# A change to a kernel

A Trainium2 kernel in raw Bass. Each change is traced through the code before it is run; then its result is given, and at the end why.

## The inputs

From the reference program:

~~~python
D_MODEL = 1024
BATCH = 1
SEQ = 256
DEPTH = 1
MEM_LEN = 256
NSA_HEAD_DIM = 64
NSA_WIDTH = D_MODEL // 2
NSA_HEADS = NSA_WIDTH // NSA_HEAD_DIM
NSA_KV_GROUPS = 2
NSA_Q_PER_KV = NSA_HEADS // NSA_KV_GROUPS
CMP_BLOCK = 32
CMP_STRIDE = 16
CMP_HIDDEN = 2 * NSA_HEAD_DIM
SLC_BLOCK = 64
SLC_TOPN = 16
SLC_QBLOCK = 64
WIN = 512
WIN_QBLOCK = 128
FORCE_SCORE = 1e4
HG_DK = 128
HG_DV = HG_DK
HG_HEADS = (D_MODEL - NSA_WIDTH) // HG_DK
HG_CHUNK = 64
XA_HEADS = 4
XA_HEAD_DIM = D_MODEL // XA_HEADS
PEER_HEADS = 8
PEER_NKEYS = 128
PEER_N_EXPERTS = PEER_NKEYS * PEER_NKEYS
PEER_DKEY = 128
PEER_TOPK = 16
PEER_TOKEN_BLOCK = 128
IN_SPLITS = (NSA_WIDTH,) + (NSA_KV_GROUPS * NSA_HEAD_DIM,) * 6 + (NSA_HEADS * 3,) + (HG_HEADS * HG_DK, HG_HEADS * HG_DK, HG_HEADS * HG_DV, HG_HEADS * HG_DV)
IN_COLS = sum(IN_SPLITS)
LN_EPS = 1e-5
NEG_INF = -1e30
DEEPNORM_ALPHA = (2.0 * DEPTH) ** 0.25
DEEPNORM_BETA = (8.0 * DEPTH) ** -0.25
_drawn_inputs = setup_inputs
def setup_inputs(seed: int = 0) -> dict:
    key = jax.random.key(seed)
    ks = jax.random.split(key, 18)
    def nrm(k, shape, scale):
        return jax.random.normal(k, shape, jnp.float32) * scale
    D = D_MODEL
    return {
        'x': nrm(ks[0], (BATCH, SEQ, D), 1.0),
        'mem': nrm(ks[1], (BATCH, MEM_LEN, D), 1.0),
        'w_in': nrm(ks[2], (DEPTH, D, IN_COLS), D ** -0.5),
        'cmp_pos': nrm(ks[3], (DEPTH, 2, CMP_BLOCK, NSA_HEAD_DIM), 0.1),
        'cmp_w1': nrm(ks[4], (DEPTH, 2, CMP_BLOCK * NSA_HEAD_DIM, CMP_HIDDEN), (CMP_BLOCK * NSA_HEAD_DIM) ** -0.5),
        'cmp_w2': nrm(ks[5], (DEPTH, 2, CMP_HIDDEN, NSA_HEAD_DIM), CMP_HIDDEN ** -0.5),
        'hgrn_lb_logits': nrm(ks[6], (DEPTH + 1, HG_HEADS, HG_DK), 0.5),
        'hgrn_norm_w': 1.0 + nrm(ks[7], (DEPTH, HG_HEADS, HG_DV), 0.02),
        'w_out': nrm(ks[8], (DEPTH, D, D), D ** -0.5 * DEEPNORM_BETA),
        'xa_wq': nrm(ks[9], (DEPTH, D, D), D ** -0.5),
        'xa_wkv': nrm(ks[10], (DEPTH, D, 2 * D), D ** -0.5),
        'xa_wo': nrm(ks[11], (DEPTH, D, D), D ** -0.5 * DEEPNORM_BETA),
        'peer_wq': nrm(ks[12], (DEPTH, D, PEER_HEADS * PEER_DKEY), D ** -0.5),
        'peer_subkeys': nrm(ks[13], (DEPTH, PEER_HEADS, 2, PEER_NKEYS, PEER_DKEY // 2), (PEER_DKEY // 2) ** -0.5),
        'peer_down': nrm(ks[14], (DEPTH, PEER_N_EXPERTS, D), D ** -0.5),
        'peer_up': nrm(ks[15], (DEPTH, PEER_N_EXPERTS, D), DEEPNORM_BETA),
        'ln_g': 1.0 + nrm(ks[16], (DEPTH, 3, D), 0.02),
        'ln_b': nrm(ks[17], (DEPTH, 3, D), 0.02),
    }
def setup_inputs(seed=0):
    import zlib
    import numpy as np
    out = dict(_drawn_inputs(seed))
    spreads = {}
    factors = {'hgrn_norm_w': 3.239}
    for name, (base, spread) in spreads.items():
        noise = np.random.default_rng([zlib.crc32(name.encode()), seed]).standard_normal(out[name].shape)
        drawn = base * np.exp(spread * noise) if base else spread * noise
        out[name] = jnp.asarray(drawn.astype(out[name].dtype))
    for name, factor in factors.items():
        out[name] = (out[name] * factor).astype(out[name].dtype)
    return out
~~~

## The kernel

This version passes the check below. Parts that the changes do not touch are left out, as marked.

~~~python
import numpy as np
import concourse.bass as bass
import concourse.mybir as mybir
FP32 = mybir.dt.float32
F32R = mybir.dt.float32r
BF16 = mybir.dt.bfloat16
F16 = mybir.dt.float16
U32 = mybir.dt.uint32
U16 = mybir.dt.uint16
ACT = mybir.ActivationFunctionType
ALU = mybir.AluOpType
AX = mybir.AxisListType
P = 128
D = 1024
S = 256
NT = S // P
KD = D // P
HD = 64
NH = 8
G = 2
REP = NH // G
CB, CS = 32, 16
NC = (S - CB) // CS + 1
HH = 4
XH = 4
PH = 8
TOPK = 16
NK = 128
E_TILES = NK * NK // P
ALPHA = 2.0 ** 0.25
EPS = 1e-5
VG = 2 * P + 3 * NH
RUNS = [("kc", "T", 0, 1), ("vc", "T", 0, 1), ("ks", "T", 0, 1), ("kw", "T", 0, 1), ("q", "T", 0, 4),
# ... lines 34 to 36 left out
CROSS_TILES = [(0, 0), (1, 0), (0, 2), (0, 4), (0, 6), (1, 2), (1, 4), (1, 6)]
JOINT = 3
def plan():
    tiles, at, use = [], {}, 0
    for name, kind, i0, count in RUNS:
# ... lines 42 to 55 left out
                    m = min(per, KD - k)
                    tiles.append((name, kind, i, k, m, cols, k == 0, k + m == KD, use))
                    k += m
                use += NT
    return tiles, at, use
TILES, AT, USES = plan()
N1 = len(TILES)
DEPTH = 4
EARLY = 8
LAST = 4
RING = 5
GATE_SCALE = 2.0 ** 15
HALF = E_TILES // 2
TOK = 8
GROUPS = S // TOK
VECTOR_READS = ("wo", "xo")
def consumers():
    count, out = [0, 0], []
    for name, kind, i, k0, m, cols, first, last, use in TILES:
        if first:
            v = int(name in VECTOR_READS)
            for _ in range(1 if kind == "T" else NT):
                count[v] += 1
                out.append((v, count[v]))
    return out, count
TAKEN, TAKEN_ALL = consumers()
def banks():
    where = []
    for name, kind, i, k0, m, cols, first, last, use in TILES:
        if first:
            for t in range(1 if kind == "T" else NT):
                home = {("wo", 0): 2, ("wo", 1): 4, ("xo", 1): 4}.get((name, i))
                where.append((use + t) % 2 if home is None else home + t)
    before = [max((v for v in range(u) if where[v] == where[u]), default=None) for u in range(len(where))]
    return where, before
BANK, BEFORE = banks()
FIRST_HALVES = [n for n, (name, *_, last, use) in enumerate(TILES) if name in VECTOR_READS and last]
UNITS = []
for pair in range(REP // 2):
    UNITS += [(b, pair, t) for b in range(2) for t in range(NT)] + [(2, pair, 0)]
XU = len(UNITS)
# ... lines 97 to 99 left out
    def gemm(k):
        nonlocal n
        for _ in range(k):
            out.append(("gemm", n))
            if AT["hf"] <= n < AT["hf"] + HH:
                out.append(("decay", n - AT["hf"]))
            n += 1
    def bare(k):
        nonlocal n
        for _ in range(k):
            out.append(("bare", n))
            if AT["hf"] <= n < AT["hf"] + HH:
                out.append(("decay", n - AT["hf"]))
            n += 1
# ... lines 114 to 184 left out
ORDER = order()
DOWN, UP = N1, N1 + E_TILES
ALL = N1 + 2 * E_TILES
POOL_FROM, POOL_TO = N1 - 4, N1 + 24
DECODE = 8
def slot(n):
    return n % EARLY if n < N1 else (n - N1 + N1 % EARLY) % RING
def slots():
    held, count, before, arrived = {}, [0] * EARLY, [], []
    for n in range(ALL):
        q = slot(n)
        before.append(held.get(q))
        held[q] = n
        count[q] += 16 if n else 0
        arrived.append(count[q])
    return before, arrived
SLOT_BEFORE, ARRIVED = slots()
def table_order():
    out = []
    g = 0
    for j in range(E_TILES):
        out.append(("down", j))
        if j == 30:
# ... lines 208 to 227 left out
TABLE_ORDER = table_order()
class Steps:
    def __init__(self, engine, semaphore):
        self.engine, self.semaphore, self.count = engine, semaphore, 0
    def __call__(self, instruction):
        instruction.then_inc(self.semaphore, 1)
        self.count += 1
        return self.count
    def wait(self, count=None):
        self.engine.wait_ge(self.semaphore, self.count if count is None else count)
def build(nc, a):
    from contextlib import ExitStack
    ctx = ExitStack()
    with ctx:
        base = -(-nc.sbuf_base // 32) * 32
        place = {"at": base}
        def sb(name, shape, dt=FP32, at=None):
            size = int(np.prod(shape[1:])) * {FP32: 4, F32R: 4, BF16: 2, F16: 2, U32: 4}[dt]
            size = -(-size // 32) * 32
            where = place["at"] if at is None else at
            if at is None:
                place["at"] += size
            return nc.alloc_sbuf_tensor_at(name, shape, dt, offset=where)
        def ps(name, shape, dt=FP32):
            return ctx.enter_context(nc.psum_tensor(name, shape, dt))
        def sem(name):
            return ctx.enter_context(nc.semaphore(name))
        ident = sb("ident", [P, P])
        identb = sb("identb", [P, P], BF16)
# ... lines 257 to 260 left out
        hi = [sb(f"hi{i}", [P, D], F32R) for i in range(DEPTH)]
        raw, lo = [], []
        def raw_slot(i):
            at = place["at"]
            raw.append(sb(f"raw{i}", [P, D]))
            lo.append(sb(f"lo{i}", [P, D], F32R, at=at))
# ... lines 267 to 269 left out
        H = sb("H", [P, E_TILES, S])
# ... lines 271 to 339 left out
        x1 = sb("x1", [P, NT, D], at=w1_at)
        w2 = sb("w2", [P, 2, HD])
        pos = sb("pos", [P, 2, CB // 2])
        hx = sb("hx", [P, 2 * G * NC])
        hy = sb("hy", [P, 2 * G * NC])
        hz = sb("hz", [P, 2 * G * NC])
        kcmp = sb("kcmp", [P, NC])
        vcmp = sb("vcmp", [NC, P])
        probs = sb("probs", [P, 4 * S])
        probsT = sb("probsT", [P, 4 * S])
        neg_max = sb("neg_max", [P, 2, NH])
        row_max = sb("row_max", [P, NH])
        row_sum = sb("row_sum", [P, 2, NH])
        coef = sb("coef", [P, G * NT * 2])
        cmp_s = sb("cmp_s", [P, G * NT * 2, NC])
        p_hi = sb("p_hi", [P, 2, S], F32R)
        p_lo = sb("p_lo", [P, 2, S], F32R)
        causal = sb("causal", [P, P], BF16)
        cmp_mask = sb("cmp_mask", [P, NT * 2, NC])
# ... lines 359 to 362 left out
        QF = sb("QF", [P, HH, S])
        KB = sb("KB", [P, HH, S])
# ... lines 365 to 374 left out
        mv = sb("mv", [P, NT, 2])
# ... lines 376 to 384 left out
        psG = [ps(f"psG{i}", [P, 512]) for i in range(2)]
        psS = ps("psS", [P, 1024])
        psT = ps("psT", [P, 1024])
        psO = ps("psO", [P, 1024])
        psM = psO[:, 512:1024]
        bank = (psG[0][:], psG[1][:], psO[:, 0:512], psO[:, 512:1024], psS[:, 0:512], psS[:, 512:1024])
        raw_in = [sem(f"raw_in{i}") for i in range(EARLY)]
        hi_done, lo_done, lo_pool, tile_used = sem("hi_done"), sem("lo_done"), sem("lo_pool"), sem("tile_used")
        x_in = [sem(f"x_in{i}") for i in range(4)]
        first_in = [sem(f"first_in{i}") for i in range(2)]
        first_hi, first_lo = sem("first_hi"), sem("first_lo")
        mem_in, const_in, comp_in = sem("mem_in"), sem("const_in"), sem("comp_in")
        rec_in, xtok_in, subk_in, ln_in = sem("rec_in"), sem("xtok_in"), sem("subk_in"), sem("ln_in")
        shift_in, out_done = sem("shift_in"), sem("out_done")
        mask_in, w1_in, norm_in = sem("mask_in"), sem("w1_in"), sem("norm_in")
        split_hi, split_lo = sem("split_hi"), sem("split_lo")
        act_took, dve_took = sem("act_took"), sem("dve_took")
        took = (act_took, dve_took)
        blocks_ready, hidden_done, parts_ready, hidden_out, tanh_done, gelu_ready = (
# ... lines 404 to 421 left out
        cross_hi, cross_lo = sem("cross_hi"), sem("cross_lo")
# ... lines 423 to 432 left out
        def unit(u):
            b, pair, t = UNITS[u]
            return b, pair, t, REP if b < 2 else G * NT * 2, P * (t + 1) if b < 2 else NC
        TURNED = (1, 2, 4, 6, 8, 10)
        def pair_of(p):
            return (p_hi[:], p_lo[:]) if p == 0 else (o_hi[:, 2:4, :], o_lo[:, 2:4, :])
        def later_half(columns, L):
            return columns.rearrange("p (n b l) -> p n b l", b=2, l=L)[:, :, 1, :]
        def cross_half(h):
            return slice(h % 2 * 512, h % 2 * 512 + 512)
        @block.sync
        def _(sp):
            for i in range(4):
                part = slice(2 * i, 2 * i + 2)
                sp.dma_start(xT[:, part, :], a["xT"][:, part, :]).then_inc(x_in[i], 16)
                if i % 2 == 0:
                    half = slice(i * D // 4, (i + 2) * D // 4)
                    sp.dma_start(raw[0][:, half], a["w_stream"][0][:, half]).then_inc(first_in[i // 2], 16)
            for n in range(1, ALL):
                if SLOT_BEFORE[n] is not None:
                    sp.wait_ge(tile_used, SLOT_BEFORE[n] + 1)
                src = a["w_stream"][n] if n < DOWN else a["down"][n - DOWN] if n < UP else a["up"][n - UP]
                sp.dma_start(raw[slot(n)][:], src).then_inc(raw_in[slot(n)], 16)
                if 3 <= n < 7:
                    kv, part = (n - 3) // 2, slice((n - 3) % 2 * CB // 4, ((n - 3) % 2 + 1) * CB // 4)
                    sp.dma_start(w1[:, kv, part, :], a["w1"][:, kv, part, :]).then_inc(w1_in, 16)
                if n == 16:
                    sp.dma_start(memT[:], a["memT"]).then_inc(mem_in, 16)
            for t in range(NT):
                for c, ready in ((0, half_ready), (1, norm_ready)):
                    cols = slice(c * 512, (c + 1) * 512)
                    sp.wait_ge(ready, 2 * NT + t + 1)
                    sp.dma_start(a["out"][t * P:(t + 1) * P, cols], x2[:, t, cols]).then_inc(out_done, 16)
            sp.wait_ge(out_done, 16 * 2 * NT)
        @block.gpsimd
        def _(pool):
# ... lines 469 to 473 left out
            for dst, name in ((pos, "pos"), (w2, "w2")):
                pool.dma_start(dst[:], a[name]).then_inc(comp_in, 16)
            pool.wait_ge(act_took, 2)
            for g in range(G):
                for par in range(2):
# ... lines 479 to 492 left out
            for n in range(POOL_FROM, POOL_TO):
                pool.wait_ge(hi_done, n + 1)
                pool.tensor_tensor(lo[slot(n)][:], raw[slot(n)][:], hi[n % DEPTH][:].bitcast(FP32), ALU.subtract)\
                    .then_inc(lo_pool, 1)
# ... lines 497 to 500 left out
        def _(act):
            def split(n):
                act.wait_ge(raw_in[slot(n)], ARRIVED[n])
                if n >= DEPTH:
                    act.wait_ge(tile_used, n - DEPTH + 1)
                act.activation(hi[n % DEPTH][:], raw[slot(n)][:], ACT.Copy).then_inc(hi_done, 1)
            def take(n):
                name, kind, i, k0, m, cols, first, last, use = TILES[n]
# ... lines 509 to 511 left out
                if kind == "T":
                    src = psG[use % 2][:, 0:S]
                    if name == "hf":
                        act.activation(Fa[:, i * S:(i + 1) * S], src, ACT.Tanh, scale=0.5).then_inc(act_took, 1)
                        return
                    if name == "pq" and i == 0:
                        act.wait_ge(cross_turned, XH)
                    dst = {"kc": kvc[:, 0, :], "vc": kvc[:, 1, :], "ks": kT[0][:], "kw": kT[1][:],
                           "q": qT[:, i % REP, :], "hq": hq[:, i % HH, :], "mk": xk[:, i, :], "xq": xq[:, i, :],
                           "pq": qryT[:, i, :]}[name]
                    act.activation(dst, src, ACT.Copy).then_inc(act_took, 1)
                    return
                for t in range(NT):
# ... lines 525 to 527 left out
                    if name == "vg":
                        act.activation(vg[:, t, 0:2 * P], src[:, 0:2 * P], ACT.Copy)
                        act.activation(vg[:, t, 2 * P:VG], src[:, 2 * P:VG], ACT.Tanh, scale=0.5).then_inc(act_took, 1)
                    elif name == "hv":
                        act.activation(hv[:, t, :], src, ACT.Copy).then_inc(act_took, 1)
                    elif name == "hg":
                        act.activation(hg[:, t, :], src, ACT.Copy)
                        act.activation(hg_t[:, t, :], src, ACT.Tanh, scale=0.5).then_inc(act_took, 1)
                    else:
                        act.activation(xv[:, t, i * 512:(i + 1) * 512], src, ACT.Copy).then_inc(act_took, 1)
            def exp_unit(u):
                b, g, t, heads, keys = unit(u)
# ... lines 540 to 551 left out
            def take_probsT(u):
                b, g, t, heads, keys = unit(u)
                act.wait_ge(turned, u + 1)
                if u:
                    act.wait_ge(pv_done, u)
                if b == 2:
                    act.activation(probsT[0:NC, 0:heads * P], psT[0:NC, 0:heads * P], ACT.Copy).then_inc(probsT_ready, 1)
                else:
                    w = heads * P * (keys // P)
                    act.activation(probsT[:, 0:w], psT[:, 0:w], ACT.Copy).then_inc(probsT_ready, 1)
            def cross_exps(h):
                act.wait_ge(cross_max, h + 1)
                if h >= 2:
                    act.wait_ge(cross_turned, h - 1)
                else:
                    act.wait_ge(turned, XU)
                for t in range(NT):
                    at = h % 2 * 512 + t * S
                    last = act.activation(probs[:, at:at + S], psS[:, at:at + S], ACT.Exp,
                                          bias=neg_max[:, h % 2, t:t + 1], scale=(D // XH) ** -0.5,
                                          accum_out=row_sum[:, h % 2, t:t + 1])
                last.then_inc(cross_exp, 1)
            def cross_take(h):
                act.wait_ge(cross_turned, h + 1)
                if h >= 2:
                    act.wait_ge(cross_valued, h - 1)
                else:
                    act.wait_ge(pv_done, XU)
                act.activation(probsT[:, cross_half(h)], psT[:, 0:512], ACT.Copy).then_inc(cross_probsT, 1)
            for i in range(4):
                part = slice(2 * i, 2 * i + 2)
                act.wait_ge(x_in[i], 16)
                act.activation(o_hi[:, part, :], xT[:, part, :], ACT.Copy).then_inc(split_hi, 1)
                if i % 2 == 0:
                    half = slice(i * D // 4, (i + 2) * D // 4)
                    act.wait_ge(first_in[i // 2], 16)
                    act.activation(hi[0][:, half], raw[0][:, half], ACT.Copy)\
                        .then_inc((first_hi, hi_done)[i // 2], 1)
            for n in range(1, DEPTH):
                split(n)
            for what, i in ORDER:
                if what in ("gemm", "bare"):
                    take(i)
                    split(i + DEPTH)
                    if i == AT["hv"]:
                        act.wait_ge(mem_in, 16)
                        act.activation(b_hi[:], memT[:], ACT.Copy).then_inc(split_hi, 1)
                elif what == "blocks":
                    act.wait_ge(lb_max, 1)
                    act.activation(lb[:, 2:4, :], lb[:, 2:4, :], ACT.Exp).then_inc(lb_exp, 1)
                elif what == "hidden":
                    act.wait_ge(hidden_done, 1)
                    act.activation(parts[:], psM[:, 0:P], ACT.Copy).then_inc(parts_ready, 1)
                elif what == "gelu":
                    act.wait_ge(hidden_done, 2)
                    act.activation(hx[:], psM[:, P:P + 2 * G * NC], ACT.Copy).then_inc(hidden_out, 1)
                    act.wait_ge(hidden_out, 2)
                    act.activation(hy[:], hy[:], ACT.Tanh, scale=(2 / np.pi) ** 0.5).then_inc(tanh_done, 1)
                elif what == "compressed":
                    act.wait_ge(cmp_done, 1)
                    act.activation(kcmp[:], psM[:, 192:192 + NC], ACT.Copy)
                    act.activation(vcmp[:], psM[0:NC, 256:256 + P], ACT.Copy).then_inc(cmp_out, 1)
                elif what == "scores":
                    exp_unit(i)
# ... lines 616 to 627 left out
                elif what == "cross_values":
                    act.wait_ge(cross_valued, i + 1)
                    act.activation(b_hi[:, 2 * i:2 * i + 2, :], psO[:, cross_half(i)].rearrange("p (k c) -> p k c", c=S),
                                   ACT.Copy).then_inc(cross_hi, 1)
                elif what == "level" and i[0] == 8:
                    act.wait_ge(level_done, 17)
                    act.activation(att_off[:], psM, ACT.Copy).then_inc(off_ready, 1)
                elif what == "read_out":
                    act.wait_ge(read_done, i + 1)
                    act.activation(oh[:, i, :], psO[:, i * 512:(i + 1) * 512], ACT.Copy).then_inc(read_out_ready, 1)
                elif what == "route":
                    for u in range(i * NT, (i + 1) * NT):
# ... lines 640 to 646 left out
                elif what == "norm":
                    w, t = i
                    act.wait_ge(var_ready, 3 + w * NT + t)
                    act.activation(std[:, t, 0:1], mv[:, t, 1:2], ACT.Sqrt).then_inc(std_ready, 1)
                elif what == "turn":
                    t = i % 2
                    dst = o_hi if i < 4 else b_hi
                    for b in range(2) if i >= 2 else (1,):
                        act.wait_ge(turn_done, TURNED[i] + (b - 1 if i >= 2 else 0))
                        act.activation(dst[:, 4 * b:4 * b + 4, t * P:(t + 1) * P],
                                       (psO if i in (2, 4) else (psS, psT)[t])[:, b * 512:(b + 1) * 512].rearrange("p (k c) -> p k c", c=P),
                                       ACT.Copy).then_inc(turn_hi, 1)
            act.wait_ge(const_in, 16 * 5)
            act.activation(warm[:], ident[:, 0:8], ACT.Gelu)
            for what, j in TABLE_ORDER:
                if what == "down":
                    act.wait_ge(tile_used, DOWN + j + 1)
                    act.activation(H[:, j, :], psG[j % 2][:, 0:S], ACT.Gelu).then_inc(h_out, 1)
                    split(DOWN + j + DEPTH)
                elif what == "softmax":
                    act.wait_ge(shifted, 1)
                    act.activation(chosen_s[:], chosen_s[:], ACT.Exp).then_inc(gate_exp, 1)
                elif what == "index":
                    act.wait_ge(index_done, 3)
                    act.activation(g_hi[:], psO[:, 2 * S:3 * S], ACT.Copy, scale=GATE_SCALE).then_inc(index_out, 1)
                    for q in range(3):
                        act.activation((i1T, i2T, gT)[q][:], psO[:, q * S:(q + 1) * S], ACT.Copy,
# ... lines 674 to 688 left out
        def _(dve):
            step = Steps(dve, dve_step)
            def rest(n):
                if POOL_FROM <= n < POOL_TO or n >= ALL:
                    return
                dve.wait_ge(hi_done, n + 1)
                dve.tensor_tensor(lo[slot(n)][:], raw[slot(n)][:], hi[n % DEPTH][:].bitcast(FP32), ALU.subtract)\
                    .then_inc(lo_done, 1)
# ... lines 697 to 714 left out
            def variance(t, st, m, eps=EPS):
                dve.bn_aggr(m[:, t, :], st[:, t, :, :].rearrange("p c s -> p (c s)")).then_inc(dve_step, 1)
                step.count += 1
                step.wait()
                dve.tensor_scalar(m[:, t, 1:2], m[:, t, 1:2], eps, None, ALU.add).then_inc(var_ready, 1)
            def normalize(w, t, z, m, sd, rs, gb):
                dve.wait_ge(ln_in, 32 * (w + 1))
                for half, ready in ((slice(0, D // 2), half_ready), (slice(D // 2, D), norm_ready)):
                    step(dve.scalar_tensor_tensor(out=z[:, half], in0=z[:, half], scalar=m[:, t, 0:1], in1=gb[:, 0, half],
                                                  op0=ALU.subtract, op1=ALU.mult))
                    if ready is half_ready:
                        dve.wait_ge(std_ready, 3 + w * NT + t)
                        step(dve.reciprocal(rs[:, t, 0:1], sd[:, t, 0:1]))
                    step.wait()
                    dve.scalar_tensor_tensor(out=z[:, half], in0=z[:, half], scalar=rs[:, t, 0:1], in1=gb[:, 1, half],
                                             op0=ALU.mult, op1=ALU.add).then_inc(ready, 1)
            def max_unit(u):
                b, g, t, heads, keys = unit(u)
                dve.wait_ge(s_done, u + 1)
                if b == 2:
# ... lines 735 to 743 left out
                    dve.tensor_tensor(cmp_s[:], cmp_s[:], row_max[:].unsqueeze(2).broadcast_to([P, heads, NC]),
                                      ALU.subtract).then_inc(max_done, 1)
                    return
                step(dve.tensor_reduce(row_max[:, 0:heads],
# ... lines 748 to 751 left out
            def cross_maxima(h):
                dve.wait_ge(cross_scored, h + 1)
                step(dve.tensor_reduce(row_max[:, 0:NT], psS[:, cross_half(h)].rearrange("p (t n) -> p t n", n=S),
                                       AX.X, ALU.max))
                step.wait()
                dve.tensor_scalar(neg_max[:, h % 2, 0:NT], row_max[:, 0:NT], -(D // XH) ** -0.5, None, ALU.mult)\
                    .then_inc(cross_max, 1)
            def cross_weigh(h):
                dve.wait_ge(cross_exp, h + 1)
                step(dve.reciprocal(coef[:, 0:NT], row_sum[:, h % 2, 0:NT]))
                step.wait()
                both = probs[:, cross_half(h)].rearrange("p (t n) -> p t n", n=S)
                dve.tensor_tensor(both, both, coef[:, 0:NT].unsqueeze(2).broadcast_to([P, NT, S]), ALU.mult)\
                    .then_inc(cross_weighed, 1)
# ... lines 766 to 790 left out
            def gather(p):
                dve.wait_ge(pair_hi, p + 1)
                high, low = pair_of(p)
                dve.tensor_tensor(low, psO[:, 0:512].rearrange("p (j n) -> p j n", n=S), high.bitcast(FP32), ALU.subtract)\
                    .then_inc(pair_lo, 1)
            def lower_bound():
# ... lines 797 to 799 left out
                dve.tensor_tensor(lb[:, 2:4, :], lb[:, 0:2, :], lb[:, 4, :].unsqueeze(1).broadcast_to([P, 2, HH]),
                                  ALU.subtract).then_inc(lb_max, 1)
                dve.wait_ge(lb_exp, 1)
                step(dve.tensor_tensor(lb[:, 4, :], lb[:, 2, :], lb[:, 3, :], ALU.add))
                step.wait()
                step(dve.reciprocal(lb[:, 5, :], lb[:, 4, :]))
                step.wait()
                step(dve.tensor_tensor(lb[:, 6, :], lb[:, 2, :], lb[:, 5, :], ALU.mult))
                step.wait()
                step(dve.tensor_scalar(lb[:, 5, :], lb[:, 6, :], -0.5, 0.5, ALU.mult, ALU.add))
                step.wait()
                step(dve.tensor_tensor(lb[:, 7, :], lb[:, 6, :], lb[:, 5, :], ALU.add))
                step.wait()
            for i in range(4):
                part = slice(2 * i, 2 * i + 2)
                dve.wait_ge(split_hi, i + 1)
                dve.tensor_tensor(o_lo[:, part, :], xT[:, part, :], o_hi[:, part, :].bitcast(FP32), ALU.subtract)\
                    .then_inc(split_lo, 1)
                if i % 2 == 0:
                    half = slice(i * D // 4, (i + 2) * D // 4)
                    dve.wait_ge((first_hi, hi_done)[i // 2], 1)
                    dve.tensor_tensor(lo[0][:, half], raw[0][:, half], hi[0][:, half].bitcast(FP32), ALU.subtract)\
                        .then_inc((first_lo, lo_done)[i // 2], 1)
            for n in range(1, DEPTH):
                rest(n)
            LOWEST = -3.0e38
            def route(h):
                lists = [(t, c) for t in range(NT) for c in range(2)]
                score = {(t, c): route_s[:, t * PH + h, c * NK:(c + 1) * NK] for t, c in lists}
                found, taken = {}, {}
                dve.wait_ge(score_out, NT * (h + 1))
                for t, c in lists:
                    found[t, c] = step(dve.max(unit_m[:, t, c, 0:8], score[t, c]))
                for t, c in lists:
                    step.wait(found[t, c])
                    taken[t, c] = step(dve.match_replace(unit_w[:, t, c, :], unit_m[:, t, c, 0:8], score[t, c], LOWEST))
                for t, c in lists:
                    step(dve.max_index(ranked_i[:, t * PH + h, c, 0:8], unit_m[:, t, c, 0:8], score[t, c]))
                for t, c in lists:
                    step.wait(taken[t, c])
                    found[t, c] = step(dve.max(unit_m[:, t, c, 8:16], unit_w[:, t, c, :]))
                for t, c in lists:
                    step.wait(found[t, c])
                    step(dve.max_index(ranked_i[:, t * PH + h, c, 8:16], unit_m[:, t, c, 8:16], unit_w[:, t, c, :]))
                summed = [step(dve.tensor_tensor(unit_c[:, t], unit_m[:, t, 0, :].unsqueeze(2).broadcast_to([P, TOPK, TOPK]),
                                                 unit_m[:, t, 1, :].unsqueeze(1).broadcast_to([P, TOPK, TOPK]), ALU.add))
                          for t in range(NT)]
                cand = [unit_c[:, t].rearrange("p a b -> p (a b)") for t in range(NT)]
                best = [chosen_s[:, t * PH + h, :] for t in range(NT)]
                at = [picked_p[:, (t * PH + h) * TOPK:(t * PH + h + 1) * TOPK] for t in range(NT)]
                for t in range(NT):
                    step.wait(summed[t])
                    found[t] = step(dve.max(best[t][:, 0:8], cand[t]))
                for t in range(NT):
                    step.wait(found[t])
                    taken[t] = step(dve.match_replace(unit_v[:, t, :], best[t][:, 0:8], cand[t], LOWEST))
                for t in range(NT):
                    step(dve.max_index(at[t][:, 0:8], best[t][:, 0:8], cand[t]))
                for t in range(NT):
                    step.wait(taken[t])
                    found[t] = step(dve.max(best[t][:, 8:16], unit_v[:, t, :]))
                for t in range(NT):
                    step.wait(found[t])
                    step(dve.max_index(at[t][:, 8:16], best[t][:, 8:16], unit_v[:, t, :]))
            for what, i in ORDER:
                if what == "gemm":
# ... lines 866 to 868 left out
                    if i == AT["hq"]:
                        dve.wait_ge(act_took, TAKEN[TILES[AT["vg"]][8] + 1][1])
                        step(dve.tensor_scalar(gate[:], vg[:, :, 2 * P:VG], 1.0, 0.5, ALU.add, ALU.mult))
                elif what == "blocks":
# ... lines 873 to 911 left out
                elif what == "silu":
                    dve.wait_ge(norm_in, 16)
                    dve.wait_ge(act_took, TAKEN[TILES[AT["hg"]][8] + i][1])
                    step(dve.scalar_tensor_tensor(out=hg[:, i, :], in0=hg_t[:, i, :], scalar=1.0, in1=hg[:, i, :],
                                                  op0=ALU.add, op1=ALU.mult))
# ... lines 917 to 941 left out
                elif what == "level" and i[0] < 8:
# ... lines 943 to 956 left out
                    else:
                        L = 1 << (j - 1)
# ... lines 959 to 964 left out
                    if t == 1 and j >= 1:
                        L = 1 << (j - 1)
# ... lines 967 to 1044 left out
            def gate_weights():
                dve.wait_ge(gate_exp, 1)
                step(dve.tensor_reduce(gate_z[:], chosen_s[:], AX.X, ALU.add))
                step.wait()
                step(dve.reciprocal(gate_z[:], gate_z[:]))
                step.wait()
                dve.tensor_tensor(chosen_s[:], chosen_s[:], gate_z[:].unsqueeze(2).broadcast_to([P, PH * NT, TOPK]),
                                  ALU.mult).then_inc(gate_ready, 1)
# ... lines 1053 to 1058 left out
                def pairs(x, n):
                    return x[:, t0:t0 + TOK].rearrange("p (k b) -> p k b", b=2).unsqueeze(2)\
                        .broadcast_to([P, TOK // 2, n, 2])
                def columns(c0, n):
                    return iota[:, c0:c0 + n, :].unsqueeze(1).broadcast_to([P, TOK // 2, n, 2])
# ... lines 1064 to 1068 left out
            def apply_gates(g):
                half, t0, s = g // GROUPS, g % GROUPS * TOK, g % 2
                if g % GROUPS == 0:
                    dve.wait_ge(h_out, (half + 1) * HALF)
                dve.wait_ge(gates_done, g + 1)
                h = H[:, half * HALF:(half + 1) * HALF, t0:t0 + TOK]
                dve.tensor_tensor(h, psO[:, s * 512:(s + 1) * 512].rearrange("p (k j) -> p j k", k=TOK), h, ALU.mult)\
                    .then_inc(gated, 1)
# ... lines 1077 to 1114 left out
        def _(pe):
            def three(out, hi_l, lo_l, hi_r, lo_r, start, stop):
                pe.matmul(out, hi_l, hi_r, start=start, stop=False)
                pe.matmul(out, hi_l, lo_r, start=False, stop=False)
                return pe.matmul(out, lo_l, hi_r, start=False, stop=stop)
            def lo_wait(n):
                if POOL_FROM <= n < POOL_TO:
                    pe.wait_ge(lo_pool, n - POOL_FROM + 1)
                else:
                    pe.wait_ge(lo_done, n + 1 if n < POOL_FROM else n + 1 - (POOL_TO - POOL_FROM))
            def gemm(n):
                name, kind, i, k0, m, cols, first, last, use = TILES[n]
                act_hi_t, act_lo_t = (b_hi, b_lo) if name in ("mk", "mv", "xo", "pq") else (o_hi, o_lo)
                if n:
                    lo_wait(n)
                if name == "mk" and i == 0:
                    pe.wait_ge(split_lo, 5)
                turned_in = 0
                if name == "wo" and i == 0 and k0 < 4:
                    pe.wait_ge(pair_lo, k0 // 2 + 1)
                if name in ("xq", "pq") and i == 0 or name == "wo" and (i, k0) == (0, 4):
                    turned_in = TURNED[2 * ("wo", "xq", "pq").index(name) + 1]
                if name == "xo" and i == 0:
                    pe.wait_ge(cross_lo, k0 // 2 + 1)
                if first:
                    for u in range(use, use + (1 if kind == "T" else NT)):
                        if BEFORE[u] is not None:
                            v, count = TAKEN[BEFORE[u]]
                            pe.wait_ge(took[v], count)
                    if BANK[use] == 2:
                        pe.wait_ge(read_out_ready, NT)
                    if BANK[use] == 4:
                        if name == "wo":
                            pe.wait_ge(turn_lo, TURNED[1])
                        else:
                            pe.wait_ge(cross_exp, XH)
                s = n % DEPTH
                if kind == "T":
                    wh = hi[s][:].rearrange("p (k c) -> p k c", c=P)
                    wl = lo[slot(n)][:].rearrange("p (k c) -> p k c", c=P)
                    for k in range(KD):
                        if turned_in and k % 4 == 0:
                            pe.wait_ge(turn_lo, turned_in - 1 + k // 4)
                        if n == 0 and k % 4 == 0:
                            pe.wait_ge((first_lo, lo_done)[k // 4], 1)
                        if n == 0 and k % 2 == 0:
                            pe.wait_ge(split_lo, k // 2 + 1)
                        mm = three(psG[use % 2][:, 0:S], wh[:, k, :], wl[:, k, :], act_hi_t[:, k, :],
                                   act_lo_t[:, k, :], k == 0, k == KD - 1)
                else:
                    for t in range(NT):
                        if turned_in:
                            pe.wait_ge(turn_lo, t + 1)
                        for kk in range(m):
                            cut = slice(kk * cols, (kk + 1) * cols)
                            k = k0 + kk
                            left_hi, left_lo = (p_hi, p_lo) if name == "wo" and k < 2 else (act_hi_t, act_lo_t)
                            mm = three(bank[BANK[use + t]][:, 0:cols], left_hi[:, k, t * P:(t + 1) * P],
                                       left_lo[:, k, t * P:(t + 1) * P], hi[s][:, cut], lo[slot(n)][:, cut],
                                       k == 0, k == KD - 1)
                        if t == 0 and n in FIRST_HALVES:
                            mm.then_inc(first_half, 1)
                mm.then_inc(tile_used, 1)
# ... lines 1178 to 1193 left out
            def scores(u):
                b, g, t, heads, keys = unit(u)
                if u == 0:
                    pe.wait_ge(const_in, 16 * 5)
                    pe.wait_ge(act_took, TAKEN[TILES[AT["vg"]][8] + 1][1])
                if b == 2:
                    pe.wait_ge(cmp_out, 1)
# ... lines 1201 to 1257 left out
            def cross_scores(h):
                pe.wait_ge(act_took, TAKEN[TILES[AT["xq"] + 2 * h + 1][8]][1])
                if h >= 2:
                    pe.wait_ge(cross_exp, h - 1)
                else:
                    pe.wait_ge(turn_lo, TURNED[3])
                for t in range(NT):
                    at = h % 2 * 512 + t * S
                    for kk in range(2):
                        mm = pe.matmul(psS[:, at:at + S], xq[:, 2 * h + kk, t * P:(t + 1) * P],
                                       xk[:, 2 * h + kk, :], start=kk == 0, stop=kk == 1)
                mm.then_inc(cross_scored, 1)
            def cross_probs(h):
                pe.wait_ge(cross_weighed, h + 1)
                if h:
                    pe.wait_ge(cross_probsT, h)
                for t in range(NT):
                    for kb in range(2):
                        mm = pe.transpose(psT[:, (t * 2 + kb) * P:(t * 2 + kb + 1) * P],
                                          probs[:, h % 2 * 512 + t * S + kb * P:h % 2 * 512 + t * S + (kb + 1) * P],
                                          ident[:])
                mm.then_inc(cross_turned, 1)
            def cross_values(h):
                pe.wait_ge(cross_probsT, h + 1)
                if h >= 2:
                    pe.wait_ge(cross_lo, h - 1)
                turned_probs = probsT[:, cross_half(h)].rearrange("p (t k n) -> p t k n", t=NT, k=2)
                for d in range(2):
                    at = h % 2 * 512 + d * S
                    for kb in range(2):
                        mm = pe.matmul(psO[:, at:at + S].rearrange("p (t n) -> p t n", t=NT),
                                       xv[:, kb, (2 * h + d) * P:(2 * h + d + 1) * P], turned_probs[:, :, kb, :],
                                       start=kb == 0, stop=kb == 1)
                mm.then_inc(cross_valued, 1)
            for what, i in ORDER:
                if what in ("gemm", "bare"):
                    gemm(i)
                elif what == "joint":
                    joint(i)
                elif what == "hidden":
                    pe.wait_ge(blocks_ready, 1)
                    pe.wait_ge(w1_in, 16 * 4)
                    for m in range(CB // 4):
                        for q in range(4):
# ... lines 1302 to 1330 left out
                elif what == "level":
# ... lines 1332 to 1339 left out
                    for h in range(HH):
# ... lines 1341 to 1349 left out
                        else:
                            L = 1 << (j - 1)
# ... lines 1352 to 1367 left out
                elif what == "route":
                    if i == 0:
                        pe.wait_ge(subk_in, 48)
                        pe.wait_ge(cross_lo, XH)
                    pe.wait_ge(act_took, TAKEN[TILES[AT["pq"] + i][8]][1])
                    for u in range(i * NT, (i + 1) * NT):
                        if u >= 4:
# ... lines 1375 to 1379 left out
                elif what == "turn":
                    t = i % 2
                    if i < 2:
                        pe.wait_ge(rec_ready, i + 1)
                    if i == 0:
                        pe.wait_ge(exp_done, XU)
                        pe.wait_ge(probsT_ready, XU)
                    elif i in (2, 3):
                        pe.wait_ge(half_ready, i - 1)
                        pe.wait_ge(turn_lo, TURNED[i - 2])
                    elif i in (4, 5):
                        pe.wait_ge(half_ready, i - 1)
                        pe.wait_ge(cross_lo, XH)
                    for k in range(KD) if i >= 2 else range(KD // 2, KD):
                        if i >= 2 and k == KD // 2:
                            pe.wait_ge(norm_ready, i - 1)
                        if i < 2:
                            src = oh[:, t, k % 4 * P:(k % 4 + 1) * P]
                        else:
                            src = (x1, x2)[i // 2 - 1][:, t, k * P:(k + 1) * P]
                        mm = pe.transpose((psO if i in (2, 4) else (psS, psT)[t])[:, k * P:(k + 1) * P], src, ident[:])
                        if k % 4 == 3:
                            mm.then_inc(turn_done, 1)
            def down(j):
                n = DOWN + j
                lo_wait(n)
                if j >= 2:
                    pe.wait_ge(h_out, j - 1)
                wh = hi[n % DEPTH][:].rearrange("p (k c) -> p k c", c=P)
                wl = lo[slot(n)][:].rearrange("p (k c) -> p k c", c=P)
                for k in range(KD):
                    mm = three(psG[j % 2][:, 0:S], wh[:, k, :], wl[:, k, :], b_hi[:, k, :], b_lo[:, k, :],
                               k == 0, k == KD - 1)
                mm.then_inc(tile_used, 1)
            def gates(g):
                s = g % 2
                pe.wait_ge(one_ready, g + 1)
                if g == 0:
                    pe.wait_ge(index_out, 4)
                if g >= 2:
                    pe.wait_ge(gated, g - 1)
                out = psO[:, s * 512:(s + 1) * 512].rearrange("p (k j) -> p k j", k=TOK)
                for k in range(TOK):
                    pe.matmul(out[:, k, :], one2[s][:, k // 2, :, k % 2], one1_hi[s][:, k // 2, :, k % 2], start=True, stop=False)
                    mm = pe.matmul(out[:, k, :], one2[s][:, k // 2, :, k % 2], one1_lo[s][:, k // 2, :, k % 2], start=False, stop=True)
                mm.then_inc(gates_done, 1)
# ... lines 1426 to 1472 left out
def tile_of(w):
    return w.reshape(KD, P, P).transpose(1, 0, 2).reshape(P, D)
# ... lines 1475 to 1478 left out
    wo = np.concatenate([w_out[:512].reshape(G, REP, HD, D).transpose(1, 0, 2, 3).reshape(512, D), w_out[512:]])
# ... lines 1480 to 1483 left out
    for n, (name, kind, i, k0, m, cols, first, last, use) in enumerate(TILES):
# ... lines 1485 to 1507 left out
def kernel(x, mem, w_in, cmp_pos, cmp_w1, cmp_w2, hgrn_lb_logits, hgrn_norm_w, w_out,
# ... lines 1509 to 1535 left out
    aps = {k: nc.dram_tensor(f"in_{k}", v.shape, mybir.dt.from_np(v.dtype), kind="ExternalInput").ap()
           for k, v in arrays.items()}
    aps["out"] = nc.dram_tensor("out_x", (S, D), FP32, kind="ExternalOutput").ap()
# ... lines 1539 to 1542 left out
~~~

## The check

Each version is built for the chip and then run in the instruction-level simulator with its race detector on. The run must end, and the outputs must be finite and agree with the reference within bounds. A version can fail by a data race, a semaphore race, a deadlock, NaN or inf, wrong values, a read of memory that it has not written, or a refusal by the build. The simulator fills memory that was never written with NaN and refuses most reads of bytes that still belong to an earlier tile.

## Change 1, to the kernel above

~~~diff
--- before.py
+++ after.py
@@ -62,6 +62,7 @@
 N1 = len(TILES)
 DEPTH = 4
 EARLY = 8
+FIRST, WARM = 2, 28
 LAST = 4
 RING = 5
 GATE_SCALE = 2.0 ** 15
@@ -195,7 +196,7 @@
         q = slot(n)
         before.append(held.get(q))
         held[q] = n
-        count[q] += 16 if n else 0
+        count[q] += 16 if n >= FIRST else 0
         arrived.append(count[q])
     return before, arrived
 SLOT_BEFORE, ARRIVED = slots()
@@ -346,6 +347,7 @@
         kcmp = sb("kcmp", [P, NC])
         vcmp = sb("vcmp", [NC, P])
         probs = sb("probs", [P, 4 * S])
+        warm_in = sb("warm_in", [P, S], BF16, at=place["at"])
         probsT = sb("probsT", [P, 4 * S])
         neg_max = sb("neg_max", [P, 2, NH])
         row_max = sb("row_max", [P, NH])
@@ -391,7 +393,8 @@
         raw_in = [sem(f"raw_in{i}") for i in range(EARLY)]
         hi_done, lo_done, lo_pool, tile_used = sem("hi_done"), sem("lo_done"), sem("lo_pool"), sem("tile_used")
         x_in = [sem(f"x_in{i}") for i in range(4)]
-        first_in = [sem(f"first_in{i}") for i in range(2)]
+        first_in = [sem(f"first_in{i}") for i in range(2 * FIRST)]
+        warm_ready = sem("warm_ready")
         first_hi, first_lo = sem("first_hi"), sem("first_lo")
         mem_in, const_in, comp_in = sem("mem_in"), sem("const_in"), sem("comp_in")
         rec_in, xtok_in, subk_in, ln_in = sem("rec_in"), sem("xtok_in"), sem("subk_in"), sem("ln_in")
@@ -448,7 +451,11 @@
                 if i % 2 == 0:
                     half = slice(i * D // 4, (i + 2) * D // 4)
                     sp.dma_start(raw[0][:, half], a["w_stream"][0][:, half]).then_inc(first_in[i // 2], 16)
-            for n in range(1, ALL):
+            for n in range(1, FIRST):
+                for c in range(2):
+                    half = slice(c * D // 2, (c + 1) * D // 2)
+                    sp.dma_start(raw[n][:, half], a["w_stream"][n][:, half]).then_inc(first_in[2 * n + c], 16)
+            for n in range(FIRST, ALL):
                 if SLOT_BEFORE[n] is not None:
                     sp.wait_ge(tile_used, SLOT_BEFORE[n] + 1)
                 src = a["w_stream"][n] if n < DOWN else a["down"][n - DOWN] if n < UP else a["up"][n - UP]
@@ -587,7 +594,12 @@
                     act.wait_ge(first_in[i // 2], 16)
                     act.activation(hi[0][:, half], raw[0][:, half], ACT.Copy)\
                         .then_inc((first_hi, hi_done)[i // 2], 1)
-            for n in range(1, DEPTH):
+            for n in range(1, FIRST):
+                for c in range(2):
+                    half = slice(c * D // 2, (c + 1) * D // 2)
+                    act.wait_ge(first_in[2 * n + c], 16)
+                    act.activation(hi[n][:, half], raw[n][:, half], ACT.Copy).then_inc((first_hi, hi_done)[c], 1)
+            for n in range(FIRST, DEPTH):
                 split(n)
             for what, i in ORDER:
                 if what in ("gemm", "bare"):
@@ -810,6 +822,7 @@
                 step.wait()
                 step(dve.tensor_tensor(lb[:, 7, :], lb[:, 6, :], lb[:, 5, :], ALU.add))
                 step.wait()
+            dve.memset(warm_in[:], 1.0).then_inc(warm_ready, 1)
             for i in range(4):
                 part = slice(2 * i, 2 * i + 2)
                 dve.wait_ge(split_hi, i + 1)
@@ -820,7 +833,13 @@
                     dve.wait_ge((first_hi, hi_done)[i // 2], 1)
                     dve.tensor_tensor(lo[0][:, half], raw[0][:, half], hi[0][:, half].bitcast(FP32), ALU.subtract)\
                         .then_inc((first_lo, lo_done)[i // 2], 1)
-            for n in range(1, DEPTH):
+            for n in range(1, FIRST):
+                for c in range(2):
+                    half = slice(c * D // 2, (c + 1) * D // 2)
+                    dve.wait_ge((first_hi, hi_done)[c], n + 1)
+                    dve.tensor_tensor(lo[n][:, half], raw[n][:, half], hi[n][:, half].bitcast(FP32), ALU.subtract)\
+                        .then_inc((first_lo, lo_done)[c], 1)
+            for n in range(FIRST, DEPTH):
                 rest(n)
             LOWEST = -3.0e38
             def route(h):
@@ -1122,16 +1141,24 @@
                     pe.wait_ge(lo_pool, n - POOL_FROM + 1)
                 else:
                     pe.wait_ge(lo_done, n + 1 if n < POOL_FROM else n + 1 - (POOL_TO - POOL_FROM))
+            def keep_busy(count):
+                for i in range(count):
+                    pe.matmul(psG[0][:, 0:S], warm_in[:, 0:P], warm_in[:], start=True, stop=True)
             def gemm(n):
                 name, kind, i, k0, m, cols, first, last, use = TILES[n]
                 act_hi_t, act_lo_t = (b_hi, b_lo) if name in ("mk", "mv", "xo", "pq") else (o_hi, o_lo)
-                if n:
+                if n >= FIRST:
                     lo_wait(n)
                 if name == "mk" and i == 0:
                     pe.wait_ge(split_lo, 5)
                 turned_in = 0
                 if name == "wo" and i == 0 and k0 < 4:
                     pe.wait_ge(pair_lo, k0 // 2 + 1)
+                if name == "pq" and i == 0:
+                    keep_busy(6)
+                if name == "wo" and (i, k0) == (0, 4):
+                    pe.wait_ge(act_took, TAKEN[TILES[AT["mv"]][8] + 1][1])
+                    keep_busy(16)
                 if name in ("xq", "pq") and i == 0 or name == "wo" and (i, k0) == (0, 4):
                     turned_in = TURNED[2 * ("wo", "xq", "pq").index(name) + 1]
                 if name == "xo" and i == 0:
@@ -1155,8 +1182,8 @@
                     for k in range(KD):
                         if turned_in and k % 4 == 0:
                             pe.wait_ge(turn_lo, turned_in - 1 + k // 4)
-                        if n == 0 and k % 4 == 0:
-                            pe.wait_ge((first_lo, lo_done)[k // 4], 1)
+                        if n < FIRST and k % 4 == 0:
+                            pe.wait_ge((first_lo, lo_done)[k // 4], n + 1)
                         if n == 0 and k % 2 == 0:
                             pe.wait_ge(split_lo, k // 2 + 1)
                         mm = three(psG[use % 2][:, 0:S], wh[:, k, :], wl[:, k, :], act_hi_t[:, k, :],
@@ -1289,6 +1316,9 @@
                                        xv[:, kb, (2 * h + d) * P:(2 * h + d + 1) * P], turned_probs[:, :, kb, :],
                                        start=kb == 0, stop=kb == 1)
                 mm.then_inc(cross_valued, 1)
+            pe.wait_ge(warm_ready, 1)
+            for i in range(WARM):
+                pe.matmul(psT[:, 0:S], warm_in[:, 0:P], warm_in[:], start=True, stop=True)
             for what, i in ORDER:
                 if what in ("gemm", "bare"):
                     gemm(i)
@@ -1390,9 +1420,13 @@
                     elif i in (4, 5):
                         pe.wait_ge(half_ready, i - 1)
                         pe.wait_ge(cross_lo, XH)
+                        if i == 5:
+                            keep_busy(4)
                     for k in range(KD) if i >= 2 else range(KD // 2, KD):
                         if i >= 2 and k == KD // 2:
                             pe.wait_ge(norm_ready, i - 1)
+                            if i == 4:
+                                keep_busy(16)
                         if i < 2:
                             src = oh[:, t, k % 4 * P:(k % 4 + 1) * P]
                         else:
~~~

### Trace

1. Hunks in order.
   - `FIRST, WARM = 2, 28`.
   - `slots()` counts `raw_in` only from tile 2.
   - `warm_in`, [128, 256] BF16, is placed at `place["at"]` without moving it.
   - `first_in` grows to 4 semaphores and `warm_ready` is new.
   - SP loads tile 1 in two halves; ACT rounds it and DVE splits it in halves, on `first_hi`/`hi_done` and `first_lo`/`lo_done`.
   - DVE fills `warm_in` with 1.0.
   - `keep_busy` writes `psG[0][:, 0:256]`. It is called at `pq` 0 (6), at `wo` (0,4) (16, after an `act_took` wait), in turn 5 (4) and in turn 4 (16).
   - The `gemm` waits for tile 1 change.
   - 28 matmuls into `psT` come before ORDER.

2. Tile 1 loading. Tile 0 uses `first_in[0]`, `first_in[1]`. Tile 1 uses `first_in[2 * n + c]`, which is 2 and 3. Each gets one DMA of 16 and one wait of 16, so no two DMAs share a count. `raw_in[1]` has 0 at tile 1 and 16 at tile 9, and SP issues exactly one DMA on it by then. Tile 2 keeps 16 on `raw_in[2]`. Slots 0 to 7 are distinct, so tile 1 has no previous holder.

3. Counters for tile 1. ACT brings `first_hi` to 1 and `hi_done` to 1 for tile 0, then 2 and 2 for tile 1. DVE waits `(first_hi, hi_done)[c], n + 1`, which is 2 and 2. It then raises `first_lo` and `lo_done` to 2. Tile 2 continues with `rest(2)` waiting `hi_done` 3. After tile 3 both done counters are 4, the old values, so every later `n + 1` wait keeps its meaning.

4. PE at tile 1. Tile 1 is `vc`, kind "T", so it enters the branch with the half waits. At k=0 it waits `first_lo` 2, and at k=4 `lo_done` 2. The columns for k 0 to 3 are 0:512, which is half 0. `hi[1]` is covered because DVE read it after ACT's increment and only then raised `lo`. The skipped `lo_wait(1)` is replaced in full. The activations `o_hi`/`o_lo` were waited for during tile 0. Tile 2 calls `lo_wait(2)`, so it waits `lo_done` 3.

5. Deadlock at the start. DVE's memset has no wait. PE waits `warm_ready` 1 and runs 28 matmuls, then tile 0. ACT and DVE need nothing from PE until tile 4. No cycle forms.

6. Operand rules. The warm matmuls take bf16 stationary [128,128] and moving [128,256] from SBUF and write 256 fp32 columns, 1 KiB, within one bank. `start=True` overwrites each time. DVE's bf16 memset goes to SBUF. All are legal.

7. Bytes of `warm_in`. `place["at"]` after `probs` is also where `probsT` starts, so `warm_in` is the first 512 bytes per partition of `probsT`. Does ACT overwrite it during the warm-up? `take_probsT(0)` waits `turned` 1, raised by a PE instruction after the 28 matmuls, and matmuls complete in program order. That closes the early race. No extra space is used.

8. Later reads of those bytes at `wo` (0,4). If turn 0, whose events sit in the hidden order, comes before it, PE has passed `probsT_ready, XU`. The `turned_in` wait for `TURNED[1]` needs the turns issued earlier on PE, so they are earlier. All writes by `take_probsT` are ordered. The next writer is `cross_take(0)`, which waits `cross_turned` 1, a later PE signal.

9. Later reads at turns 4, 5 and `pq` 0. PE has passed `cross_probsT` 4 in `cross_values(3)`. ACT printed no later write to `probsT`. No race there.

10. What do these reads return? They return fp32 probabilities read as bf16 pairs, no longer ones. Low halves of fp32 words are nearly arbitrary, so some of the 16384 words per read very likely form bf16 NaN or inf. The results go to `psG[0]` as possible NaN. Does anything read them? The next T tile on bank 0 begins with `k == 0` as `start`, which overwrites over the same 256 columns. `xq` and `pq` write 0:256 and ACT reads 0:S. `down(0)` also starts fresh. The dummy values never reach an output. The bytes are written memory, not the NaN fill, though they were written under the name `probsT`. Whether the checker objects to discarded NaN or to the changed name is not shown; this stays as risk.

11. `psG[0]` in turn 4. The `xo` i=0 units have no home for either t. The T runs before it total kc, vc, ks, kw 4, q 4, hq 4, hf 4, mk 8, xq 8, and the other runs add 2 per column block. With the unseen runs taken whole, `use` is even, so t=0 lies in `psG[0]` and t=1 in `psG[1]`. `keep_busy(16)` follows `norm_ready` 3, raised by DVE after normalizing x2 t=0, which needed the residual add from `psG[0]`. The bank is free by then.

12. Turn 5 and `pq`. Both follow turn 4 on PE, and no printed line gives bank 0 a new reader between. `keep_busy(6)` precedes the BEFORE wait, but the bank's last contents were already consumed. `pq` then overwrites.

13. `psG[0]` at `wo` (0,4). `wo` i=0 accumulates in banks 2 and 3, untouched. Bank 0 last held a unit of `mv`. The new wait names unit `AT["mv"]` use + 1, column block 0, t=1, if AT gives the first run. Is the ACT read of bank 0's last unit ordered? At `wo` (0,0), `BANK[use] == 2` makes PE wait `read_out_ready, NT`, raised by ACT, a strict FIFO. If ACT takes the last `mv` before the read-out, the read has ended. The event order and AT for split runs lie in the omitted `plan` and `order`. No printed line proves a race, and the bank wait is partly open.

14. `psT` warm-up. No engine reads `psT` until PE's own transposes later, which overwrite. The Trainium skill's PSUM page has a matmul with `first_mm` clear the bits of its bank, and no group is open in `psT` then.

15. Weighing. The counters, slots and halves of tile 1 close exactly. The riskiest accesses are the late `warm_in` reads of `probsT` bytes, ordered by `probsT_ready`/`cross_probsT`, with results discarded by `start`. Next is `psG[0]` at `wo` (0,4), guarded by `act_took`. If something fails, NaN in the discarded products is the leading candidate, then a conflict on `psG[0]`. The printed lines carry the output unchanged, so a pass is the likelier forecast.

Verdict before the run: it passes the check (chance of passing: 60 in 100).

### Result

The version read memory that it had not written, or went out of bounds.

~~~text
RuntimeError: Attempt to read data for sbuf tensor warm_in_143 (id: 100) accessed memory that's potentially conflicting with
  - probsT_144 (line 251, 
~~~

## Trying a fix

Steps 8 to 10 settled who writes when, but the bytes also have an owner. The message, cut after "(line 251, ", refuses a read of `warm_in_143` because its bytes conflict with `probsT_144`. `sb("warm_in", ..., at=place["at"])` does not advance `place["at"]`, so `probsT` starts at the same offset. The 28 opening matmuls read `warm_in` before `take_probsT(0)` can write there. Every `keep_busy` call comes later: at `wo` (0, 4), in turns 4 and 5, and at `pq` 0. By then ACT has written `probsT` and nothing refills `warm_in`, so the line in `keep_busy` is the fault at all four places. A repair has to give the late matmuls an operand that is still live. `ident` is one: PE has waited for `const_in` in `scores(0)`, and its own transposes read `ident` in these same phases. Space for a separate `warm_in` cannot be confirmed from the printed lines, and a second memset would destroy probabilities still in use unless newly ordered.

~~~diff
--- before.py
+++ after.py
@@ -1144,5 +1144,5 @@
             def keep_busy(count):
                 for i in range(count):
-                    pe.matmul(psG[0][:, 0:S], warm_in[:, 0:P], warm_in[:], start=True, stop=True)
+                    pe.matmul(psG[0][:, 0:P], ident[:], ident[:], start=True, stop=True)
             def gemm(n):
                 name, kind, i, k0, m, cols, first, last, use = TILES[n]
~~~

The late matmuls now read `ident`, loaded and finite, and write 128 fp32 columns inside `psG[0]`, which the next group overwrites with `start`. The early `warm_in` reads stay ahead of the first write of `probsT`. No space, count or semaphore changes. The remaining risk is a fault the refusal hid: at `wo` (0, 4) the wait names unit `AT["mv"]` use + 1, and the last `mv` unit in bank 0 might still be being read. A pass is likelier. Chance of passing: 80 in 100.

The patched version passed the check.

The run confirms that `keep_busy` was the only refused reader of `warm_in`; the patched version was not run on a chip. The patch cures the fault and keeps all four calls with their counts. It gives up the bf16 operands and the 256-column width: each late matmul is now fp32 over 128 columns. No other printed place needs mending.

Two claims need care. The cause says a second memset "would destroy probabilities still in use unless newly ordered". At turns 4 and 5 and `pq` 0 none is still in use: PE has issued `cross_values(3)` and waited `cross_lo, XH`. A refill there would need a DVE write and a wait by PE, but no value of `probsT` is still wanted. That `const_in` covers the load of `ident` rests on left-out lines.

## Why change 1 failed

The check's text gives the rule: the simulator refuses most reads of bytes that still belong to an earlier tile. Here that tile is `probsT`, written before the late reads. The last tensor written on shared bytes owns them, whatever becomes of the product. Before the change no `warm_in` lay over `probsT`. The opening matmuls keep the rule, because they follow the memset and precede `take_probsT(0)`.

On a chip (not run) the late reads are ordered after the `probsT` writes. Their products land in `psG[0]`, and on the printed lines the next group there begins with `start` true, which the Trainium skill's PSUM page says overwrites. The output would likely be unharmed, so only the checker objects.

The trace in hindsight. Step 10 had the fault in hand: "They return fp32 probabilities read as bf16 pairs, no longer ones." It then left the decisive point open: "Whether the checker objects to discarded NaN or to the changed name is not shown". That was false. The check's text says the simulator "refuses most reads of bytes that still belong to an earlier tile", and it makes no exception for a discarded product. Steps 7 to 9 ordered the reads against the writes. Ordering rules out a race, but it also guarantees that the bytes belong to `probsT` at each `keep_busy`.

Step 15 weighed ordering and discarded results, and ranked NaN and a `psG[0]` conflict as the leading failures. The ownership failure was certain and came first.

Step 13's open doubt about `psG[0]` at `wo` (0, 4) is a second suspicion, not a shown fault. The patched version keeps the same `act_took` wait and the same bank there, and no race was reported.

To carry over. When a scratch tensor is placed over another buffer's bytes, list every read through the scratch name, including those in helpers called late. As the simulator refuses most other reads, each should come after a write under its own name with no write of the other buffer in between, even if its result is thrown away.
